# A change to a kernel

A Trainium2 kernel in Tile for eight cores. Each change is traced through the code before it is run; then its result is given, and at the end why.

## The inputs

From the reference program:

~~~python
D_MODEL = 2048
BATCH = 1
SEQ = 256
DEPTH = 1
CHUNK = 64
H_A = 8
DK_A = 128
DV_A = 128
D_A = H_A * DK_A
H_B = 8
DH_B = 128
D_B = H_B * DH_B
N_PAST_CHUNKS = 8
BAND = N_PAST_CHUNKS + 1
REL_FUTURE = CHUNK - 1
REL_PAST = 2 * CHUNK - 1
N_REL = REL_FUTURE + REL_PAST + 1
D_FF = -(-8 * D_MODEL // (3 * 256)) * 256
N_IN = 4 * D_A + 3 * D_B + 2 * D_MODEL
EPS = 1e-6
N_MIXERS = 3
EXPAND = 2
D_INNER = EXPAND * D_MODEL
CHUNK_2 = 128
A_GROUPS = 8
A_GROUP_DIM = D_INNER // A_GROUPS
B_GROUPS = 8
B_GROUP_DIM = D_INNER // B_GROUPS
POOL_WINDOWS = (2, 4, 8, 16)
C_GROUPS = len(POOL_WINDOWS)
C_GROUP_DIM = D_INNER // C_GROUPS
_drawn_inputs = setup_float32
def setup_float32(seed=0):
    out = dict(first_inputs(seed))
    for name, value in second_inputs(seed + 1).items():
        if name != "x":
            out[name + "_2"] = value
    return out
def setup_float32(seed=0):
    import zlib
    import numpy as np
    out = dict(_drawn_inputs(seed))
    spreads = {}
    factors = {'b_gate': 8.0,
     'norm_mix': 5.113,
     'norm_ffn': 15.246,
     'hgrn_lb_logits': 2.679,
     'hgrn_out_gain': 7.382,
     'q_gain': 8.0,
     'k_gain': 8.0,
     'rel_bias': 22.373,
     'a_v_gain_2': 59.624,
     'a_norm_2': 8.0,
     'a_b_s_2': 8.0}
    for name, (base, spread) in spreads.items():
        noise = np.random.default_rng([zlib.crc32(name.encode()), seed]).standard_normal(out[name].shape)
        drawn = base * np.exp(spread * noise) if base else spread * noise
        out[name] = __import__('jax').numpy.asarray(drawn.astype(out[name].dtype))
    for name, factor in factors.items():
        out[name] = (out[name] * factor).astype(out[name].dtype)
    return out
def setup_inputs():
    return {k: jnp.asarray(v).astype(jnp.bfloat16) for k, v in setup_float32(0).items()}
~~~

## The kernel

This version passes the check below. Parts that the changes do not touch are left out, as marked.

~~~python
from contextlib import ExitStack
import numpy as np
import concourse.bass as bass
from concourse import mybir
BF = mybir.dt.bfloat16
F32 = mybir.dt.float32
AF = mybir.ActivationFunctionType
OP = mybir.AluOpType
AX = mybir.AxisListType
ALL = ("core_a", "core_b", "hbm")
EPS = 1e-6
D = 2048
NL = 8
def input_shard_spec():
    return {
        "b_gate": (None, None),
        "norm_ffn": (None, ALL),
        "hgrn_lb_logits": (None, ALL),
        "hgrn_out_gain": (None, ALL),
        "rel_bias": (None, ALL, None),
        "w_proj_a": (None, None, ALL),
        "w_proj_b": (None, None, ALL),
        "w_out": (None, None, ALL),
        "w_ffn_out": (None, ALL, None),
        "a_norm_2": (None, ALL),
        "a_v_gain_2": (None, ALL),
# ... lines 27 to 31 left out
def kernel(tc, ins, outs):
    nc = tc.nc
    groups = [list(range(8))]
    V, S, T, G = nc.vector, nc.scalar, nc.tensor, nc.gpsimd
    pid = nc.sync.partition_id()
    ET = mybir.EngineType
    with ExitStack() as es0:
        def pool(name, bufs=1, kind="sb", **kw):
            f = {"sb": tc.sbuf_pool, "ps": tc.psum_pool}[kind]
            return es0.enter_context(f(name=name, bufs=bufs, **kw))
        cp = pool("const")
        wp = pool("wring", 20)
        b4p = pool("b4", 3)
        dstp = pool("dst")
        ap = pool("act")
        mp = pool("tmp", 2)
        dp = es0.enter_context(tc.tile_pool(name="dram", bufs=1, space=bass.MemoryType.DRAM))
# ... lines 49 to 52 left out
        es0.enter_context(tc.manual_schedule(engines={ET.PE, ET.SP, ET.Activation, ET.DVE, ET.Pool}))
        def shaped(v, shape):
            if len(shape) == 2:
                return v.rearrange("p (a b) -> p a b", a=shape[0])
            if len(shape) == 3:
                return v.rearrange("p (a b c) -> p a b c", a=shape[0], b=shape[1])
            return v
        def b4(name, shape=(8, 256)):
            t = b4p.tile([128, 2064], BF, name=name, tag="b4")
            return shaped(t[:, 0:int(np.prod(shape))], shape)
        def accA():
            return accpA.tile([128, 512], F32, name="accA", tag="accA")
        def accB():
            return accpB.tile([128, 512], F32, name="accB", tag="accB")
        turn = [0]
        def acc():
            turn[0] += 1
            return accA() if turn[0] % 2 else accB()
        def acc2():
            return accp2.tile([128, 512], F32, name="acc2", tag="acc2")
        def tpf():
            return tpp.tile([128, 512], F32, name="tpf", tag="tp")
        def tpb():
            return tpp.tile([128, 1024], BF, name="tpb", tag="tp")
        dst = [dstp.tile([128, 2064], BF, name=f"dst{i}") for i in range(6)]
        vall = [dstp.tile([128, 8, 2], BF, name=f"vall{h}") for h in range(2)]
        def dview(i, shape):
            return shaped(dst[i][:, 0:int(np.prod(shape))], shape)
        cc = es0.enter_context(tc.collective(replica_groups=groups, shared_outs=[d[:] for d in dst + vall], sems=16))
        cursor = [0]
        def exchange(dst_, src, a2a=False):
            sem = cc.sems[cursor[0]]
            cursor[0] += 1
            if a2a:
                n = cc.remote_dma_broadcast_einops(dst_, src, remote_sem=sem, rearrange="R p S f -> S p R f")
            else:
                n = cc.remote_dma_broadcast_einops(dst_, src, remote_sem=sem, repeat="R p f -> S p R f")
            cc.wait_inc(sem, n, acquire=[dst_])
        pending, issued = [], []
        DEPTH = 3
        def gate(ins_):
            pending.append(ins_)
        def dep(d, on):
            tc.add_manual_dep(d.ins, on.ins.name,
                              mybir.DependencyInfo(mybir.DependencyClass.Sync, mybir.DependencyReason.DATA),
                              reason="order")
        def wdma(limit=True, **kw):
            d = nc.sync.dma_start(**kw)
            while pending:
                dep(d, pending.pop())
            return d
        def wtile(shape):
            t = wp.tile([128, 2048], BF, name="w", tag="w")
            return shaped(t[:, 0:int(np.prod(shape))], shape)
        def slot(ds):
            issued.append(ds)
        gm16 = cp.tile([16, 128], BF, name="gm16")
        S.dma_start(out=gm16[:], in_=ins["norm_mix"][0, :].rearrange("(j p) -> j p", p=128))
        x_sb = []
        for h in range(2):
            t = b4(f"x{h}", (D,))
            n = 4 if h == 0 else 2
            for i in range(n):
                sl = slice(i * D // n, (i + 1) * D // n)
                wdma(out=t[:, sl], in_=ins["x"][0, h * 128:(h + 1) * 128, sl])
            x_sb.append(t)
        w_in = ins["w_in"][0, :, :].rearrange("(j p) (s c) -> p j s c", p=128, c=1024)
        wA, wB, wG = [], [], []
        w_g = ins["w_in"][0, :, 7168:11264].rearrange("(j p) (s c) -> p j s c", p=128, c=2048)
        def load_wG(q):
            t = wtile((4, 2, 256))
            for sgm in range(2):
                d = wdma(out=t[:, :, sgm, :], in_=w_g[:, q * 4:q * 4 + 4, sgm, bass.ds(pid * 256, 256)])
            slot(d)
            wG.append(t)
        for q in range(4):
            t = wtile((4, 3, 128))
            for sgm in range(3):
                wdma(out=t[:, :, sgm, :], in_=w_in[:, q * 4:q * 4 + 4, sgm, bass.ds(pid * 128, 128)])
            wA.append(t)
            if q % 2 == 1:
                load_wG(q // 2)
        I32 = mybir.dt.int32
        cst = cp.tile([128, 19 * 128], BF, name="cst")
        ident = cst[:, 0:128]
        anti = cst[:, 128:256]
        suf = cst[:, 256:384]
# ... lines 140 to 143 left out
        identf = cp.tile([128, 128], F32, name="identf")
        ident2 = cp.tile([128, 128], BF, name="ident2")
        tI = mp.tile([128, 128], I32, name="tI", bufs=1)
        pI = mp.tile([128, 128], I32, name="pI", bufs=1)
        dF = mp.tile([128, 128], F32, name="dF", bufs=1)
        sF = mp.tile([128, 128], F32, name="sF", bufs=1)
        xF = mp.tile([128, 128], F32, name="xF", bufs=1)
        wz = cp.tile([128, 512], BF, name="wz")
# ... lines 152 to 157 left out
        def bc_load(ap_, n, name):
            t = cp.tile([128, n], BF, name=name)
            G.dma_start(out=t[:], in_=ap_.partition_broadcast(128))
            return t
        def col_load(ap_, k, name):
            t = cp.tile([128, k], BF, name=name)
            with nc.allow_non_contiguous_dma("small"):
                G.dma_start(out=t[:], in_=ap_.rearrange("(j p) -> p j", p=128))
            f = cp.tile([128, k], F32, name=name + "f")
            return f, t
        lgt = bc_load(ins["hgrn_lb_logits"][:, :].rearrange("a b -> (a b)"), 256, "lgt")
        ext = dp.tile([1, 512], BF, name="ext")
# ... lines 170 to 176 left out
        G.iota(dF[:], pattern=[[1, 128]], base=0, channel_multiplier=-1, allow_small_or_imprecise_dtypes=True)
        G.iota(sF[:], pattern=[[1, 128]], base=-127, channel_multiplier=1, allow_small_or_imprecise_dtypes=True)
        tb = mp.tile([128, 8, 128], BF, name="tb", tag="t2d")[:, 0:7, :]
        G.memset(tb, 0.0)
# ... lines 181 to 183 left out
        nhalf = cp.tile([128, 2], F32, name="nhalf")
        G.memset(nhalf[:], -0.5)
        epst = cp.tile([128, 1], F32, name="epst")
        G.memset(epst[:], EPS)
        onesf = cp.tile([128, 128], F32, name="onesf")
        G.memset(onesf[:], 1.0)
        one1 = cp.tile([128, 1], F32, name="one1")
        G.memset(one1[:], 1.0)
        onesb = cp.tile([128, 1], BF, name="onesb")
        G.memset(onesb[:], 1.0)
        gout = bc_load(ins["hgrn_out_gain"][0, :], 128, "gout")
        qg, qgb = col_load(ins["q_gain"][0, :], 1, "qg")
        kg, kgb = col_load(ins["k_gain"][0, :], 1, "kg")
        brev = cp.tile([128, 256], BF, name="brev")
        e_ap = ext[0:1, 0:256]
        G.dma_start(out=brev[:], in_=bass.AP(tensor=e_ap.tensor, offset=e_ap.offset, ap=[[1, 128], [1, 256]]))
        for q in range(4):
            t = wtile((4, 3, 128))
            for sgm in range(3):
                wdma(out=t[:, :, sgm, :], in_=w_in[:, q * 4:q * 4 + 4, 4 + sgm, bass.ds(pid * 128, 128)])
            wB.append(t)
        wS = wtile((16, 128))
        for q in range(2):
            wdma(out=wS[:, q * 8:q * 8 + 8, :], in_=w_in[:, q * 8:q * 8 + 8, 3, bass.ds(pid * 128, 128)])
        bgt = cp.tile([128, 4], BF, name="bgt")
        with nc.allow_non_contiguous_dma("small"):
            for sgm in range(2):
                wdma(out=bgt[:, 2 * sgm:2 * sgm + 2],
                     in_=ins["b_gate"][0, bass.ds(pid * 256 + sgm * 2048, 256)].rearrange("(j p) -> p j", p=128))
        for q in range(2, 4):
            load_wG(q)
        def limited(d):
            if len(issued) >= DEPTH:
                dep(d, issued[-DEPTH])
        xm = ap.tile([128, 2, 256], BF, name="xm")
        wdma(out=xm[:], in_=ins["x"][0, :, bass.ds(pid * 256, 256)].rearrange("(h p) c -> p h c", p=128))
        wP = []
        for nm in ("w_proj_a", "w_proj_b"):
            t = wtile((8, 256))
            d = wdma(out=t, in_=ins[nm][0, :, :].rearrange("(j p) c -> p j c", p=128))
            limited(d)
            slot(d)
            wP.append(t)
        vgain = cp.tile([128, 512], BF, name="vgain")
        fnorm = cp.tile([128, 256], BF, name="fnorm")
        ws = cp.tile([128, 128], BF, name="ws")
        ganb = cp.tile([128, 2], BF, name="ganb")
        gan = cp.tile([128, 2], F32, name="gan")
        bsb = cp.tile([128, 1], BF, name="bsb")
        bs = cp.tile([128, 1], F32, name="bs")
        def load_late():
            with nc.allow_non_contiguous_dma("small"):
                wdma(out=ganb[:], in_=ins["a_norm_2"][0, :].rearrange("(j p) -> p j", p=128))
                wdma(out=bsb[:], in_=ins["a_b_s_2"][0, 0, :].rearrange("(j p) -> p j", p=128))
            wdma(out=ws[:], in_=ins["a_w_s_2"][0, 0, :, :])
            wdma(out=vgain[:], in_=ins["a_v_gain_2"][0, :].partition_broadcast(128))
            wdma(out=fnorm[:], in_=ins["final_norm_2"][:].partition_broadcast(128))
        wO, wf, wFO, wAI, wAO = [], [], {}, {}, []
        def load_wO(qs_):
            for q in qs_:
                t = wtile((8, 256))
                d = wdma(out=t, in_=ins["w_out"][0, q * 1024:(q + 1) * 1024, :].rearrange("(j p) c -> p j c", p=128))
                limited(d)
                slot(d)
                wO.append(t)
        w_f = ins["w_ffn_in"][0, :, :].rearrange("(j p) (g c) -> p j g c", p=128, g=2)
        FK = (128, 128, 128, 128, 128, 64)
        def load_wf(pc, qs_, gs_=(0, 1)):
            if len(wf) <= pc:
                wf.append([])
            n, nj = (256, 4) if pc == 0 else (448, 2)
            for q in qs_:
                if gs_[0] == 0:
                    wf[pc].append(wtile((nj, 2, n)))
                t = wf[pc][q]
                for g in gs_:
                    d = wdma(out=t[:, :, g, :], in_=w_f[:, q * nj:q * nj + nj, g, bass.ds(pid * 704 + pc * 256, n)])
                    if g == 0:
                        limited(d)
                if gs_[-1] == 1:
                    slot(d)
        def load_FO(ks_):
            for k in ks_:
                t = wtile((2048,))
                d = wdma(out=t[0:FK[k], :], in_=ins["w_ffn_out"][0, k * 128:k * 128 + FK[k], :])
                limited(d)
                slot(d)
                wFO[k] = t
        w_a = ins["a_w_in_2"][0, :, :].rearrange("(j p) (s c) -> p j s c", p=128, c=4096)
        def load_AI(sgm, qs_=range(4)):
            wAI.setdefault(sgm, [])
            for q in qs_:
                t = wtile((4, 512))
                d = wdma(out=t, in_=w_a[:, q * 4:q * 4 + 4, sgm, bass.ds(pid * 512, 512)])
                limited(d)
                slot(d)
                wAI[sgm].append(t)
        def load_AO():
            for k in range(4):
                t = wtile((2048,))
                d = wdma(out=t, in_=ins["a_w_out_2"][0, k * 128:(k + 1) * 128, :])
                limited(d)
                slot(d)
                wAO.append(t)
        def rsqrt(out, mean):
            G.tensor_scalar(out, mean, EPS, None, op0=OP.add)
            G.tensor_tensor(out, out, nhalf[:, 0:out.shape[1]], op=OP.pow)
        def rsqrt_act(out, mean):
            S.activation(out, mean, AF.Ln, bias=epst[:])
            S.activation(out, out, AF.Exp, scale=-0.5)
        def hilo(out, src):
            V.tensor_copy(out[:, 0:1], src)
            V.tensor_tensor(out[:, 1:2], src, out[:, 0:1], op=OP.subtract)
        wps = accB()
        def warm0(n):
            for _ in range(n):
                T.matmul(wps[:], lhsT=wz[:, 0:128], rhs=wz[:], start=True, stop=True)
        S.preload_act_table_set("natural_log_exp_and_others")
        hT = ap.tile([128, 16, 256], BF, name="hT")
        gmixf = cp.tile([128, 16], F32, name="gmixf")
        warm0(5)
        ps = tpb()
        T.transpose(ps[:, 0:16], gm16[:], ident[0:16, 0:16])
        V.tensor_copy(gmixf[:], ps[:, 0:16])
        rx, hrx, rxs, nrx = [], [], [], []
        for h in range(2):
            for j4 in range(4):
                ps = tpb()
                for jj in range(4):
                    j = j4 * 4 + jj
                    T.transpose(ps[:, jj * 128:(jj + 1) * 128], x_sb[h][:, j * 128:(j + 1) * 128], ident)
                warm0(1)
                V.tensor_tensor(hT[:, j4 * 4:j4 * 4 + 4, h * 128:(h + 1) * 128],
# ... lines 317 to 319 left out
            ss = mp.tile([128, 1], F32, name="ssx")
            S.activation(junk, x_sb[h], AF.Square, scale=D ** -0.5, accum_out=ss[:])
            r = cp.tile([128, 1], F32, name=f"rx{h}")
            rsqrt_act(r[:], ss[:])
            rx.append(r)
        lb = cp.tile([128, 128], F32, name="lb")
        omlh = cp.tile([128, 128], F32, name="omlh")
        mx = mp.tile([128, 128], F32, name="lbm", bufs=1)
        e01 = mp.tile([128, 2, 128], F32, name="e01", bufs=1)
        V.tensor_tensor(mx[:], lgt[:, 0:128], lgt[:, 128:256], op=OP.max)
        for i in range(2):
            V.tensor_tensor(e01[:, i, :], lgt[:, i * 128:(i + 1) * 128], mx[:], op=OP.subtract)
        S.activation(e01[:], e01[:], AF.Exp)
        S.preload_act_table_set("silu_and_others")
        V.tensor_tensor(mx[:], e01[:, 0, :], e01[:, 1, :], op=OP.add)
        V.reciprocal(mx[:], mx[:])
        V.tensor_tensor(lb[:], e01[:, 0, :], mx[:], op=OP.mult)
# ... lines 337 to 339 left out
        for h in range(2):
            a = cp.tile([128, 1], F32, name=f"hrx{h}")
            b = cp.tile([128, 1], F32, name=f"rxs{h}")
            V.tensor_scalar(a[:], rx[h][:], 0.5, None, op0=OP.mult)
            V.tensor_scalar(b[:], rx[h][:], 128.0 ** -0.5, None, op0=OP.mult)
            nrx.append(cp.tile([128, 1], F32, name=f"nrx{h}"))
# ... lines 346 to 355 left out
        V.tensor_copy(mask3[:, 0, :], tb[:, 0, :])
        V.tensor_tensor(mask3[:, 1:7, :], tb[:, 1:7, :], tb[:, 0:6, :], op=OP.subtract)
        V.tensor_copy(mask3[:, 7, :], ident)
        V.tensor_scalar(anti, sF[:], 0.0, None, op0=OP.is_equal)
        V.tensor_scalar(identf[:], xF[:], 0.0, None, op0=OP.is_equal)
# ... lines 361 to 363 left out
        qkg = cp.tile([128, 1], F32, name="qkg")
# ... lines 365 to 367 left out
        dg = mp.tile([128, 2, 128], F32, name="dg", bufs=1)
        for h in range(2):
            G.tensor_scalar(dg[:, h, :], identf[:], rx[h][:], None, op0=OP.mult)
        def proj_q(pss, w, n, q):
            for h in range(2):
                for jj in range(4):
                    j = q * 4 + jj
                    T.matmul(pss[h][:, 0:n], lhsT=hT[:, j, h * 128:(h + 1) * 128], rhs=w[q][:, jj, :, :],
                             start=(j == 0), stop=(j == 15))
        gps = [acc2(), acc2()]
        def gates(q, jr=range(4)):
            for jj in jr:
                j = q * 4 + jj
                for i in range(4):
                    T.matmul(gps[i // 2][:, (i % 2) * 256:(i % 2) * 256 + 256],
                             lhsT=wG[q][:, jj, i // 2, (i % 2) * 128:(i % 2) * 128 + 128],
                             rhs=hT[:, j, :], start=(j == 0 and i % 2 == 0), stop=(j == 15), skip_group_check=True)
# ... lines 385 to 390 left out
        th = mp.tile([128, 2, 128], F32, name="th0", tag="u1")
        f = mp.tile([128, 2, 128], F32, name="f", tag="u1")
        lf = mp.tile([128, 2, 128], F32, name="lf", tag="u2")
        lh = mp.tile([128, 2, 2, 128], BF, name="lh", tag="u3")
        kk = mp.tile([128, 2, 128], BF, name="kk", bufs=1)
        qs = mp.tile([128, 2, 128], BF, name="qs", bufs=1)
        gs = mp.tile([128, 2, 128], F32, name="gs", tag="u2")
        vv = mp.tile([128, 2, 128], BF, name="vv", bufs=1)
# ... lines 399 to 414 left out
        kqT = mp.tile([128, 2, 2, 128], BF, name="kqT", tag="u3")
        ps = tpb()
# ... lines 417 to 420 left out
        E = [mp.tile([128, NL, 128], BF, name="E", tag="t2a") for _ in range(2)]
        qt = [mp.tile([128, NL, 128], BF, name="qt", tag="t2b") for _ in range(2)]
        kt = [mp.tile([128, NL, 128], BF, name="kt", tag="t2c") for _ in range(2)]
        sc = [mp.tile([128, NL * 128], BF, name="sc", tag="t2d") for _ in range(2)]
        def decay(h, b2):
            sl = slice(b2 * 512, (b2 + 1) * 512)
            dps = accA()
            T.matmul(dps[:], lhsT=lh[:, 0, h, :], rhs=lev[:, sl], start=True, stop=False)
            T.matmul(dps[:], lhsT=lh[:, 1, h, :], rhs=lev[:, sl], start=False, stop=True)
            S.activation(E[h][:, b2 * 4:b2 * 4 + 4, :], dps[:].rearrange("p (a b) -> p a b", a=4), AF.Exp)
            lo, hi = b2 * 4, b2 * 4 + 4
            kh = min(hi, 7)
            V.tensor_tensor(kt[h][:, lo:kh, :], E[h][:, lo:kh, :],
                            kqT[:, h, 0:1, :].to_broadcast([128, kh - lo, 128]), op=OP.mult)
            V.tensor_tensor(qt[h][:, lo:hi, :], E[h][:, lo:hi, :],
                            kqT[:, h, 1:2, :].to_broadcast([128, hi - lo, 128]), op=OP.mult)
        def scores(h, b2):
            sl = slice(b2 * 512, (b2 + 1) * 512)
            sps = accA()
            for l in range(b2 * 4, b2 * 4 + 4):
                o = sps[:, (l - b2 * 4) * 128:(l - b2 * 4 + 1) * 128]
                if l < 7:
                    T.matmul(o, lhsT=kt[h][:, l, :], rhs=qt[h][:, l, :], start=True, stop=True)
                else:
                    T.matmul(o, lhsT=kqT[:, h, 0, :], rhs=kqT[:, h, 1, :], start=True, stop=True)
            V.tensor_tensor(sc[h][:, sl], sps[:], mask[:, sl], op=OP.mult)
        st = cp.tile([128, 128], BF, name="state")
        ya = mp.tile([128, 2, 128], BF, name="ya", bufs=1)
        ops = []
        def hgrn_o(h):
            if h == 0:
                ob = accA()
                ops.extend([ob[:, 0:128], ob[:, 128:256]])
            o = ops[h]
            if h == 1:
                T.matmul(o, lhsT=qt[1][:, 7, :], rhs=st[:], start=True, stop=False)
            for l in range(8):
                T.matmul(o, lhsT=sc[h][:, l * 128:(l + 1) * 128], rhs=vv[:, h, :], start=(h == 0 and l == 0), stop=(l == 7))
        sso = mp.tile([128, 2], F32, name="sso", bufs=1)
        def hgrn_sq(h):
            jk = mp.tile([128, 128], BF, name="jk")
            S.activation(jk[:], ops[h], AF.Square, scale=128.0 ** -0.5, accum_out=sso[:, h:h + 1])
# ... lines 463 to 465 left out
        ps = tpf()
        rbc = cp.tile([128, 256], F32, name="rbc")
# ... lines 468 to 472 left out
        sp = tpf()
        T.matmul(sp[:, 0:128], lhsT=suf, rhs=lh[:, 0, 0, :], start=True, stop=False)
        T.matmul(sp[:, 0:128], lhsT=suf, rhs=lh[:, 1, 0, :], start=False, stop=True)
        esf = mp.tile([128, 128], BF, name="es", bufs=1)
        S.activation(esf[:], sp[:, 0:128], AF.Exp)
        ks = mp.tile([128, 128], BF, name="ks", bufs=1)
# ... lines 479 to 486 left out
        ssq = mp.tile([128, 2, 2], F32, name="ssqk", bufs=1)
        qk = [mp.tile([128, 2, 128], F32, name="qk", tag="u4") for _ in range(2)]
        vb = [cp.tile([128, 128], BF, name=f"vb{h}") for h in range(2)]
        for h in range(2):
            for i in range(2):
                jk = mp.tile([128, 128], BF, name="jk")
# ... lines 493 to 512 left out
        kTs = cp.tile([128, 256], F32, name="kTs")
        qT = [mp.tile([128, 128], F32, name="qT") for _ in range(2)]
        sg = mp.tile([128, 2, 128], F32, name="sg", tag="u1")
# ... lines 516 to 518 left out
        bg2 = cp.tile([128, 4], F32, name="bg2")
# ... lines 520 to 531 left out
        P = [mp.tile([128, 256], BF, name="P") for _ in range(2)]
        sm = [mp.tile([128, 1], F32, name="sm") for _ in range(2)]
        for h in range(2):
# ... lines 535 to 540 left out
            nm = mp.tile([128, 1], F32, name="nm")
# ... lines 542 to 551 left out
        PT = mp.tile([128, 3, 128], BF, name="PT", bufs=1)
        ps = tpb()
# ... lines 554 to 559 left out
        def y_send(y, name, di):
            msg = ap.tile([128, 2, 128], BF, name=name)
            ps = tpb()
            for h in range(2):
                T.transpose(ps[:, h * 128:(h + 1) * 128], y[:, h, :], ident)
            e = V.tensor_copy(msg[:], ps[:, 0:256].rearrange("p (a b) -> p a b", a=2))
            d = dview(di, (8, 2, 128))
            exchange(d.rearrange("p r a b -> p r (a b)"), msg[:].rearrange("p a b -> p (a b)"))
            return d, e
        gates(2, jr=range(3, 4))
        yb = mp.tile([128, 2, 128], BF, name="yb", bufs=1)
        yaall, _ = y_send(ya, "yamsg", 0)
        op_ = tpf()
        T.matmul(op_[:, 0:128], lhsT=PT[:, 0, :], rhs=vb[0][:], start=True, stop=True)
        T.matmul(op_[:, 128:256], lhsT=PT[:, 1, :], rhs=vb[0][:], start=True, stop=False)
        T.matmul(op_[:, 128:256], lhsT=PT[:, 2, :], rhs=vb[1][:], start=False, stop=True)
        for h in range(2):
            V.tensor_scalar(yb[:, h, :], op_[:, h * 128:(h + 1) * 128], sm[h][:], None, op0=OP.mult)
# ... lines 578 to 584 left out
        gT = ap.tile([128, 4, 256], F32, name="gT")
        S.preload_act_table_set("silu_and_others")
        for i in range(4):
            V.tensor_tensor(gT[:, i, :], gps[i // 2][:, (i % 2) * 256:(i % 2) * 256 + 256], rbc[:], op=OP.mult)
            S.activation(gT[:, i, :], gT[:, i, :], AF.Tanh, bias=bg2[:, i:i + 1], scale=0.5)
        mall, xall, x2all = [None] * 2, [None] * 2, [None] * 2
        mmsg = [ap.tile([128, 2, 128], BF, name=f"mmsg{h}") for h in range(2)]
        x1 = [ap.tile([128, 2, 128], F32, name=f"x1T{h}") for h in range(2)]
        xmsg = [ap.tile([128, 258], BF, name=f"xmsg{h}") for h in range(2)]
        ymsg2 = [ap.tile([128, 258], BF, name=f"ymsgb{h}") for h in range(2)]
        x2 = [ap.tile([128, 2, 128], F32, name=f"x2T{h}") for h in range(2)]
        mA = [mp.tile([128, 2, 128], F32, name="mrg", tag="u4") for _ in range(2)]
        mps = [None, None]
        def mergeA(h, blks=(0, 1)):
            hs = slice(h * 128, (h + 1) * 128)
            if blks[0] == 0:
                mps[h] = acc()
            ps = mps[h]
            for blk in blks:
                for r in range(8):
                    T.matmul(ps[:, blk * 128:(blk + 1) * 128], lhsT=wP[0][:, r, blk * 128:(blk + 1) * 128],
                             rhs=yaall[:, r, h, :], start=(r == 0), stop=(r == 7))
            if blks[-1] == 1:
                V.scalar_tensor_tensor(mA[h][:], gT[:, 0:2, hs], 1.0, ps[:, 0:256].rearrange("p (a b) -> p a b", a=2),
                                       op0=OP.add, op1=OP.mult)
        def mergeB(h):
            hs = slice(h * 128, (h + 1) * 128)
            for blk in range(2):
                ps = acc()
# ... lines 614 to 616 left out
                m = mp.tile([128, 128], F32, name="mb")
                V.scalar_tensor_tensor(m[:], gT[:, 2 + blk, hs], 1.0, ps[:, 0:128], op0=OP.add, op1=OP.mult)
                e = V.tensor_tensor(mmsg[h][:, blk, :], m[:], mA[h][:, blk, :], op=OP.add)
            mall[h] = dview(2 + h, (8, 2, 128))
            exchange(mall[h].rearrange("p r a b -> p r (a b)"), mmsg[h][:].rearrange("p a b -> p (a b)"))
            return e
        def warm(n):
            ps = acc()
            for _ in range(n):
                T.matmul(ps[:], lhsT=ident, rhs=lev[:, 0:512], start=True, stop=True)
        mergeA(0)
        mergeA(1, (0,))
# ... lines 629 to 634 left out
        def send_x(h, msg, src, gain, sq, dst_, di):
            if src is not None:
                V.tensor_tensor(msg[h][:, 0:256].rearrange("p (a b) -> p a b", a=2), src,
                                gain[:].unsqueeze(2).to_broadcast([128, 2, 128]), op=OP.mult)
            sp = tpf()
            for blk in range(2):
                T.matmul(sp[:, 0:1], lhsT=sq[:, blk, :], rhs=onesb[:], start=(blk == 0), stop=(blk == 1))
            V.tensor_copy(msg[h][:, 256:257], sp[:, 0:1])
            e = V.tensor_tensor(msg[h][:, 257:258], sp[:, 0:1], msg[h][:, 256:257], op=OP.subtract)
            dst_[h] = dview(di, (8, 258))
            exchange(dst_[h], msg[h][:])
            return e
        hgain = cp.tile([128, 2], F32, name="hgain")
        V.tensor_scalar(hgain[:], gffn[:], 0.5, None, op0=OP.mult)
        def outp(h, mid=None):
            pss = [acc(), acc()]
            sq = mp.tile([128, 2, 128], BF, name="sq")
            for blk in range(2):
                o = pss[blk][:, 0:128]
                T.matmul(o, lhsT=xm[:, h, blk * 128:(blk + 1) * 128], rhs=ident2[:], start=True, stop=False)
                for j in range(16):
                    T.matmul(o, lhsT=wO[j // 8][:, j % 8, blk * 128:(blk + 1) * 128],
                             rhs=mall[h][:, j // 2, j % 2, :], start=False, stop=(j == 15))
                    if mid and blk == 0 and j == 4:
                        mid()
                S.activation(sq[:, blk, :], o, AF.Square, scale=0.5 * D ** -0.5)
                V.tensor_scalar(xmsg[h][:, blk * 128:(blk + 1) * 128], o, hgain[:, blk:blk + 1], None, op0=OP.mult)
            return sq, pss
        def outp_fin(h, pss):
            for blk in range(2):
                V.tensor_scalar(x1[h][:, blk, :], pss[blk][:, 0:128], 0.5, None, op0=OP.mult)
        warm(2)
        sq0, ps0 = outp(0)
        def mid_x():
            gate(send_x(0, xmsg, None, gffn, sq0, xall, 4))
            load_wf(0, (3,))
            outp_fin(0, ps0)
# ... lines 672 to 677 left out
        load_wf(1, range(8))
        load_FO((5, 0, 1, 2, 3, 4))
        load_late()
        load_AI(1)
        def rstd_all(src, name, act=False):
            s_ = mp.tile([128, 1], F32, name=name + "s")
            V.tensor_reduce(s_[:], src[:, :, 256:258], axis=AX.XY, op=OP.add)
            r = mp.tile([128, 1], F32, name=name)
            (rsqrt_act if act else rsqrt)(r[:], s_[:])
            return r
        part, rcv, sqs = [None] * 2, [None] * 2, [None] * 2
        actT = [ap.tile([128, 6, 128], BF, name=f"actT{h}") for h in range(2)]
        rff = [None, None]
        def xT(src, h, j):
            return src[h][:, j // 2, (j % 2) * 128:(j % 2) * 128 + 128]
        def ffn_a(h):
            rff[h] = rstd_all(xall[h], "r1")
            ps = acc()
            for j in range(16):
                T.matmul(ps[:], lhsT=xT(xall, h, j), rhs=wf[0][j // 4][:, j % 4, :, :], start=(j == 0), stop=(j == 15))
            return ffn_act(h, ps[:, 0:256], ps[:, 256:512], 256)
        def ffn_b(h, p2, js):
            for j in js:
                for g in range(2):
                    T.matmul(p2[g][:, 0:448], lhsT=xT(xall, h, j), rhs=wf[1][j // 2][:, j % 2, g, :],
                             start=(j == 0), stop=(j == 15))
        def ffn_act(h, pg, pu, n):
            sl = mp.tile([128, 448], F32, name="sil", tag="t2a")
            S.activation(sl[:, 0:n], pg, AF.Silu, scale=rff[h][:])
            act = mp.tile([128, 448], BF, name="actf")
            V.scalar_tensor_tensor(act[:, 0:n], pu, rff[h][:], sl[:, 0:n], op0=OP.mult, op1=OP.mult)
            return act
        def ffn_t(h, pc, act):
            n = 256 if pc == 0 else 448
            ps = tpb()
            for i in range(0, n, 128):
                c = min(128, n - i)
                T.transpose(ps[0:c, i:i + 128], act[:, i:i + c], ident)
            if pc == 0:
                V.tensor_copy(actT[h][:, 0:2, :], ps[:, 0:256].rearrange("p (a b) -> p a b", a=2))
            else:
                V.tensor_copy(actT[h][:, 2:5, :], ps[:, 0:384].rearrange("p (a b) -> p a b", a=3))
                V.tensor_copy(actT[h][0:64, 5, :], ps[0:64, 384:512])
        def evac(dst_, g, ps):
            o = dst_[:, 2 * g:2 * g + 2, :].rearrange("p a b -> p (a b)")
            if g == 3:
                S.activation(o[:, 0:224], ps[:, 0:224], AF.Copy)
                return V.tensor_copy(o[:, 224:512], ps[:, 224:512])
            if g % 2 == 0:
                S.activation(o, ps[:], AF.Copy)
                return None
            return V.tensor_copy(o, ps[:])
        def ffn_out(h, act2, mid=None, mid2=None):
            part[h] = b4(f"part{h}")
            rcv[h] = dview(h, (8, 256))
            pss = [acc() for _ in range(4)]
            def mm(g, ks_):
                for k in ks_:
                    T.matmul(pss[g][:], lhsT=actT[h][0:FK[k], k, :], rhs=wFO[k][0:FK[k], g * 512:(g + 1) * 512],
                             start=(k == 0), stop=(k == 4))
            for g in range(4):
                mm(g, (0, 1))
            if act2 is not None:
                ffn_t(h, 1, act2)
            if mid:
                mid()
            for g in range(4):
                mm(g, (5,))
            for g in (0, 1, 2):
                mm(g, (2, 3, 4))
                evac(part[h], g, pss[g])
                if mid2 and g == 0:
                    mid2()
            mm(3, (2, 3, 4))
            e = evac(part[h], 3, pss[3])
            exchange(rcv[h], part[h], a2a=True)
            return e
        def x2_sum(h):
            ps = tpf()
            for blk in range(2):
                for r in range(8):
                    T.matmul(ps[:, blk * 128:(blk + 1) * 128], lhsT=rcv[h][:, r, blk * 128:(blk + 1) * 128], rhs=ident,
                             start=(r == 0), stop=(r == 7))
            V.tensor_tensor(x2[h][:], ps[:, 0:256].rearrange("p (a b) -> p a b", a=2), x1[h][:], op=OP.add)
            sq = mp.tile([128, 2, 128], BF, name="sq")
            S.activation(sq[:], x2[h][:], AF.Square, scale=D ** -0.5)
            sqs[h] = sq
        part2, rcv2 = [None] * 2, [None] * 2
        vmsg = [ap.tile([128, 2], BF, name=f"vmsg{h}") for h in range(2)]
        ygT = [ap.tile([128, 4, 128], BF, name=f"ygT{h}") for h in range(2)]
        ra, hra, vps, us, vst = [None] * 2, [None] * 2, [None] * 2, [None] * 2, [None] * 2
        def a_rstd(h):
            ra[h] = rstd_all(x2all[h], "r2")
            hra[h] = mp.tile([128, 1], F32, name="hr2")
            V.tensor_scalar(hra[h][:], ra[h][:], 0.5, None, op0=OP.mult)
        def aproj(ps, h, sgm, qs_):
            for q in qs_:
                for jj in range(4):
                    j = q * 4 + jj
                    T.matmul(ps[:], lhsT=x2all[h][:, j // 2, (j % 2) * 128:(j % 2) * 128 + 128],
                             rhs=wAI[sgm][q][:, jj, :], start=(j == 0), stop=(j == 15))
        def v_fin(h, pv):
            v_ = mp.tile([128, 512], F32, name="gv", tag="t2a")
            S.activation(v_[:], pv[:], AF.Gelu_apprx_tanh, scale=ra[h][:])
            jk = mp.tile([128, 512], BF, name="jkv", bufs=1)
            vss = mp.tile([128, 1], F32, name="vss")
            S.activation(jk[:], v_[:], AF.Square, scale=4096.0 ** -0.5, accum_out=vss[:])
            hilo(vmsg[h][:], vss[:])
            exchange(vall[h][:], vmsg[h][:])
            vp = mp.tile([128, 512], BF, name="vp", tag="u2")
            V.tensor_tensor(vp[:], v_[:], vgain[:], op=OP.mult)
            vps[h] = vp
        def u_fin(h, pu):
            u = mp.tile([128, 512], F32, name="u", tag="t2b")
            S.activation(u[:], pu[:], AF.Gelu_apprx_tanh, scale=ra[h][:])
            us[h] = u
        def g_fin(h, pg):
            t_ = mp.tile([128, 512], F32, name="th", tag="t2c")
            S.activation(t_[:], pg[:], AF.Tanh, scale=hra[h][:])
            V.scalar_tensor_tensor(t_[:], t_[:], 1.0, pg[:], op0=OP.add, op1=OP.mult)
            V.scalar_tensor_tensor(us[h][:], t_[:], hra[h][:], us[h][:], op0=OP.mult, op1=OP.mult)
        def v_rstd(h):
            vs = mp.tile([128, 1], F32, name="vs")
            V.tensor_reduce(vs[:], vall[h][:], axis=AX.XY, op=OP.add)
            rsqrt(vs[:], vs[:])
            wss = mp.tile([128, 128], BF, name="wss")
            V.tensor_scalar(wss[:], wsT[:], vs[:], None, op0=OP.mult)
            vst[h] = wss
        def mix(h):
            psv = acc2()
            T.matmul(psv[:], lhsT=vst[h][:], rhs=vps[h][:], start=True, stop=True)
            return psv
        def y_fin(h, psv):
            y = mp.tile([128, 512], BF, name="yg", tag="u3")
            V.scalar_tensor_tensor(y[:], psv[:], bs[:], us[h][:], op0=OP.add, op1=OP.mult)
            return y
        def a_t(h, y):
            ps = tpb()
            for i in range(4):
                T.transpose(ps[:, i * 128:(i + 1) * 128], y[:, i * 128:(i + 1) * 128], ident)
            V.tensor_copy(ygT[h][:], ps[:, 0:512].rearrange("p (a b) -> p a b", a=4))
        def a_out(h, mid=None):
            part2[h] = b4(f"part2{h}")
            rcv2[h] = dview(2 + h, (8, 256))
            for g in range(4):
                ps = acc()
                for k in range(4):
                    T.matmul(ps[:], lhsT=ygT[h][:, k, :], rhs=wAO[k][:, g * 512:(g + 1) * 512], start=(k == 0), stop=(k == 3))
                if mid and g == 2:
                    mid()
                evac(part2[h], g, ps)
            exchange(rcv2[h], part2[h], a2a=True)
        fmsg = [ap.tile([128, 258], BF, name=f"fmsg{h}") for h in range(2)]
        fall, fps = [None, None], [None, None]
        def fin_pre(h, bank):
            fps[h] = [bank(), bank()]
            for blk in range(2):
                T.matmul(fps[h][blk][:, 0:128], lhsT=x2[h][:, blk, :], rhs=identf[:], start=True, stop=False)
        def fin_sum(h):
            fss = mp.tile([128, 2], F32, name="fss")
            for blk in range(2):
                o = fps[h][blk][:, 0:128]
                for r in range(8):
                    T.matmul(o, lhsT=ident, rhs=rcv2[h][:, r, blk * 128:(blk + 1) * 128], start=False, stop=(r == 7))
                jk = mp.tile([128, 128], BF, name="jkf")
                S.activation(jk[:], o, AF.Square, scale=D ** -0.5, accum_out=fss[:, blk:blk + 1])
                if blk == 0:
                    V.tensor_tensor(fmsg[h][:, 0:128], o, fnorm[:, 0:128], op=OP.mult)
            V.tensor_tensor(fmsg[h][:, 128:256], fps[h][1][:, 0:128], fnorm[:, 128:256], op=OP.mult)
            V.tensor_tensor(fmsg[h][:, 256:257], fss[:, 0:1], fss[:, 1:2], op=OP.add)
            V.scalar_tensor_tensor(fmsg[h][:, 257:258], fss[:, 0:1], fss[:, 1:2], fmsg[h][:, 256:257],
                                   op0=OP.add, op1=OP.subtract)
            fall[h] = dview(h, (8, 258))
            exchange(fall[h], fmsg[h][:])
        def fin_out(h):
            r = rstd_all(fall[h], "rf", act=True)
            o = b4(f"o{h}")
            for lo, hi, act in ((6, 8, True), (0, 2, False), (2, 4, False), (4, 6, False)):
                oc = o[:, lo:hi, :]
                if act:
                    S.activation(oc, fall[h][:, lo:hi, 0:256], AF.Copy, scale=r[:])
                else:
                    V.tensor_scalar(oc, fall[h][:, lo:hi, 0:256], r[:], None, op0=OP.mult)
                q = nc.scalar if act else nc.sync
                q.dma_start(out=outs[0][0, h * 128:(h + 1) * 128, lo * 256:hi * 256], in_=oc.rearrange("p a b -> p (a b)"))
        a0 = ffn_a(0)
        b0 = ffn_a(1)
# ... lines 865 to 876 left out
        def mid():
            V.tensor_copy(gan[:], ganb[:])
            V.tensor_copy(bs[:], bsb[:])
            x2_sum(0)
        def mid2():
            gated.append(send_x(0, ymsg2, x2[0][:], gan, sqs[0], x2all, 4))
# ... lines 883 to 890 left out
        wsT = cp.tile([128, 128], F32, name="wsT")
        ps = tpb()
        T.transpose(ps[:, 0:128], ws[:], ident)
        V.tensor_copy(wsT[:], ps[:, 0:128])
        a_rstd(0)
# ... lines 896 to 898 left out
        aproj(pv, 0, 1, range(3, 4))
        pu = acc2()
        aproj(pu, 0, 0, range(1))
        e = send_x(1, ymsg2, x2[1][:], gan, sqs[1], x2all, 5)
        gate(e)
        load_AI(2, range(1, 4))
        load_AO()
        v_fin(0, pv)
        aproj(pu, 0, 0, range(1, 4))
        u_fin(0, pu)
        v_rstd(0)
        a_rstd(1)
# ... lines 911 to 913 left out
        v_fin(1, pv)
        pu = acc()
        aproj(pu, 1, 0, range(4))
        u_fin(1, pu)
        v_rstd(1)
        pg = acc()
# ... lines 920 to 939 left out
~~~

## The check

Each version is built for the chip and then run in the instruction-level simulator with its race detector on. The run must end, and the outputs must be finite and agree with the reference within bounds. A version can fail by a data race, a semaphore race, a deadlock, NaN or inf, wrong values, a read of memory that it has not written, or a refusal by the build. The simulator fills memory that was never written with NaN and refuses most reads of bytes that still belong to an earlier tile. Tile gives a tile its slot at its first write; tiles of one tag take their slots in the order in which the code first writes them, while other ready work may be reordered; a deadlock over slots is found when the kernel is built.

## Change 1, to the kernel above

~~~diff
--- before.py
+++ after.py
@@ -4,6 +4,7 @@
 from concourse import mybir
 BF = mybir.dt.bfloat16
 F32 = mybir.dt.float32
+U16 = mybir.dt.uint16
 AF = mybir.ActivationFunctionType
 OP = mybir.AluOpType
 AX = mybir.AxisListType
@@ -74,13 +75,14 @@
             return tpp.tile([128, 512], F32, name="tpf", tag="tp")
         def tpb():
             return tpp.tile([128, 1024], BF, name="tpb", tag="tp")
-        dst = [dstp.tile([128, 2064], BF, name=f"dst{i}") for i in range(6)]
+        dst = [dstp.tile([128, 2080], BF, name=f"dst{i}") for i in range(6)]
         vall = [dstp.tile([128, 8, 2], BF, name=f"vall{h}") for h in range(2)]
         def dview(i, shape):
             return shaped(dst[i][:, 0:int(np.prod(shape))], shape)
         cc = es0.enter_context(tc.collective(replica_groups=groups, shared_outs=[d[:] for d in dst + vall], sems=16))
         cursor = [0]
         def exchange(dst_, src, a2a=False):
+            dst_, src = dst_.bitcast(U16), src.bitcast(U16)
             sem = cc.sems[cursor[0]]
             cursor[0] += 1
             if a2a:
@@ -247,7 +249,6 @@
                 slot(d)
                 wO.append(t)
         w_f = ins["w_ffn_in"][0, :, :].rearrange("(j p) (g c) -> p j g c", p=128, g=2)
-        FK = (128, 128, 128, 128, 128, 64)
         def load_wf(pc, qs_, gs_=(0, 1)):
             if len(wf) <= pc:
                 wf.append([])
@@ -265,8 +266,15 @@
         def load_FO(ks_):
             for k in ks_:
                 t = wtile((2048,))
-                d = wdma(out=t[0:FK[k], :], in_=ins["w_ffn_out"][0, k * 128:k * 128 + FK[k], :])
-                limited(d)
+                if k == 5:
+                    for i in range(2):
+                        d = wdma(out=t[i * 64:i * 64 + 64, 0:1024],
+                                 in_=ins["w_ffn_out"][0, 640:704, i * 1024:i * 1024 + 1024])
+                        if i == 0:
+                            limited(d)
+                else:
+                    d = wdma(out=t, in_=ins["w_ffn_out"][0, k * 128:k * 128 + 128, :])
+                    limited(d)
                 slot(d)
                 wFO[k] = t
         w_a = ins["a_w_in_2"][0, :, :].rearrange("(j p) (s c) -> p j s c", p=128, c=4096)
@@ -291,9 +299,6 @@
         def rsqrt_act(out, mean):
             S.activation(out, mean, AF.Ln, bias=epst[:])
             S.activation(out, out, AF.Exp, scale=-0.5)
-        def hilo(out, src):
-            V.tensor_copy(out[:, 0:1], src)
-            V.tensor_tensor(out[:, 1:2], src, out[:, 0:1], op=OP.subtract)
         wps = accB()
         def warm0(n):
             for _ in range(n):
@@ -639,8 +644,7 @@
             sp = tpf()
             for blk in range(2):
                 T.matmul(sp[:, 0:1], lhsT=sq[:, blk, :], rhs=onesb[:], start=(blk == 0), stop=(blk == 1))
-            V.tensor_copy(msg[h][:, 256:257], sp[:, 0:1])
-            e = V.tensor_tensor(msg[h][:, 257:258], sp[:, 0:1], msg[h][:, 256:257], op=OP.subtract)
+            e = V.tensor_copy(msg[h][:, 256:258].bitcast(F32), sp[:, 0:1])
             dst_[h] = dview(di, (8, 258))
             exchange(dst_[h], msg[h][:])
             return e
@@ -681,7 +685,7 @@
         load_AI(1)
         def rstd_all(src, name, act=False):
             s_ = mp.tile([128, 1], F32, name=name + "s")
-            V.tensor_reduce(s_[:], src[:, :, 256:258], axis=AX.XY, op=OP.add)
+            V.tensor_reduce(s_[:], src[:, :, 256:src.shape[2]].bitcast(F32), axis=AX.XY, op=OP.add)
             r = mp.tile([128, 1], F32, name=name)
             (rsqrt_act if act else rsqrt)(r[:], s_[:])
             return r
@@ -704,20 +708,17 @@
         def ffn_act(h, pg, pu, n):
             sl = mp.tile([128, 448], F32, name="sil", tag="t2a")
             S.activation(sl[:, 0:n], pg, AF.Silu, scale=rff[h][:])
-            act = mp.tile([128, 448], BF, name="actf")
+            act = mp.tile([128, 512], BF, name="actf")
             V.scalar_tensor_tensor(act[:, 0:n], pu, rff[h][:], sl[:, 0:n], op0=OP.mult, op1=OP.mult)
+            if n == 448:
+                V.scalar_tensor_tensor(act[:, 448:512], pu[:, 384:448], rff[h][:], sl[:, 384:448], op0=OP.mult, op1=OP.mult)
             return act
         def ffn_t(h, pc, act):
-            n = 256 if pc == 0 else 448
+            k0, nk = (0, 2) if pc == 0 else (2, 4)
             ps = tpb()
-            for i in range(0, n, 128):
-                c = min(128, n - i)
-                T.transpose(ps[0:c, i:i + 128], act[:, i:i + c], ident)
-            if pc == 0:
-                V.tensor_copy(actT[h][:, 0:2, :], ps[:, 0:256].rearrange("p (a b) -> p a b", a=2))
-            else:
-                V.tensor_copy(actT[h][:, 2:5, :], ps[:, 0:384].rearrange("p (a b) -> p a b", a=3))
-                V.tensor_copy(actT[h][0:64, 5, :], ps[0:64, 384:512])
+            for i in range(nk):
+                T.transpose(ps[:, i * 128:i * 128 + 128], act[:, i * 128:i * 128 + 128], ident)
+            V.tensor_copy(actT[h][:, k0:k0 + nk, :], ps[:, 0:nk * 128].rearrange("p (a b) -> p a b", a=nk))
         def evac(dst_, g, ps):
             o = dst_[:, 2 * g:2 * g + 2, :].rearrange("p a b -> p (a b)")
             if g == 3:
@@ -733,7 +734,7 @@
             pss = [acc() for _ in range(4)]
             def mm(g, ks_):
                 for k in ks_:
-                    T.matmul(pss[g][:], lhsT=actT[h][0:FK[k], k, :], rhs=wFO[k][0:FK[k], g * 512:(g + 1) * 512],
+                    T.matmul(pss[g][:], lhsT=actT[h][:, k, :], rhs=wFO[k][:, g * 512:(g + 1) * 512],
                              start=(k == 0), stop=(k == 4))
             for g in range(4):
                 mm(g, (0, 1))
@@ -741,8 +742,10 @@
                 ffn_t(h, 1, act2)
             if mid:
                 mid()
-            for g in range(4):
-                mm(g, (5,))
+            for g in (0, 2, 1, 3):
+                rows = slice(g // 2 * 64, g // 2 * 64 + 64)
+                T.matmul(pss[g][:], lhsT=actT[h][rows, 5, :], rhs=wFO[5][rows, g % 2 * 512:g % 2 * 512 + 512],
+                         start=False, stop=False)
             for g in (0, 1, 2):
                 mm(g, (2, 3, 4))
                 evac(part[h], g, pss[g])
@@ -780,9 +783,7 @@
             v_ = mp.tile([128, 512], F32, name="gv", tag="t2a")
             S.activation(v_[:], pv[:], AF.Gelu_apprx_tanh, scale=ra[h][:])
             jk = mp.tile([128, 512], BF, name="jkv", bufs=1)
-            vss = mp.tile([128, 1], F32, name="vss")
-            S.activation(jk[:], v_[:], AF.Square, scale=4096.0 ** -0.5, accum_out=vss[:])
-            hilo(vmsg[h][:], vss[:])
+            S.activation(jk[:], v_[:], AF.Square, scale=4096.0 ** -0.5, accum_out=vmsg[h][:].bitcast(F32))
             exchange(vall[h][:], vmsg[h][:])
             vp = mp.tile([128, 512], BF, name="vp", tag="u2")
             V.tensor_tensor(vp[:], v_[:], vgain[:], op=OP.mult)
@@ -798,7 +799,7 @@
             V.scalar_tensor_tensor(us[h][:], t_[:], hra[h][:], us[h][:], op0=OP.mult, op1=OP.mult)
         def v_rstd(h):
             vs = mp.tile([128, 1], F32, name="vs")
-            V.tensor_reduce(vs[:], vall[h][:], axis=AX.XY, op=OP.add)
+            V.tensor_reduce(vs[:], vall[h][:].bitcast(F32), axis=AX.XY, op=OP.add)
             rsqrt(vs[:], vs[:])
             wss = mp.tile([128, 128], BF, name="wss")
             V.tensor_scalar(wss[:], wsT[:], vs[:], None, op0=OP.mult)
@@ -827,14 +828,14 @@
                     mid()
                 evac(part2[h], g, ps)
             exchange(rcv2[h], part2[h], a2a=True)
-        fmsg = [ap.tile([128, 258], BF, name=f"fmsg{h}") for h in range(2)]
+        fmsg = [ap.tile([128, 260], BF, name=f"fmsg{h}") for h in range(2)]
         fall, fps = [None, None], [None, None]
         def fin_pre(h, bank):
             fps[h] = [bank(), bank()]
             for blk in range(2):
                 T.matmul(fps[h][blk][:, 0:128], lhsT=x2[h][:, blk, :], rhs=identf[:], start=True, stop=False)
         def fin_sum(h):
-            fss = mp.tile([128, 2], F32, name="fss")
+            fss = fmsg[h][:, 256:260].bitcast(F32)
             for blk in range(2):
                 o = fps[h][blk][:, 0:128]
                 for r in range(8):
@@ -844,15 +845,12 @@
                 if blk == 0:
                     V.tensor_tensor(fmsg[h][:, 0:128], o, fnorm[:, 0:128], op=OP.mult)
             V.tensor_tensor(fmsg[h][:, 128:256], fps[h][1][:, 0:128], fnorm[:, 128:256], op=OP.mult)
-            V.tensor_tensor(fmsg[h][:, 256:257], fss[:, 0:1], fss[:, 1:2], op=OP.add)
-            V.scalar_tensor_tensor(fmsg[h][:, 257:258], fss[:, 0:1], fss[:, 1:2], fmsg[h][:, 256:257],
-                                   op0=OP.add, op1=OP.subtract)
-            fall[h] = dview(h, (8, 258))
+            fall[h] = dview(h, (8, 260))
             exchange(fall[h], fmsg[h][:])
         def fin_out(h):
             r = rstd_all(fall[h], "rf", act=True)
             o = b4(f"o{h}")
-            for lo, hi, act in ((6, 8, True), (0, 2, False), (2, 4, False), (4, 6, False)):
+            for lo, hi, act in ((6, 8, True), (0, 3, False), (3, 6, False)):
                 oc = o[:, lo:hi, :]
                 if act:
                     S.activation(oc, fall[h][:, lo:hi, 0:256], AF.Copy, scale=r[:])
~~~

### Trace

1. The hunks in order.
 - `U16` is a new dtype name.
 - `dst` tiles go from 2064 to 2080 bf16 columns, six tiles.
 - `exchange` views both sides as uint16.
 - `FK` goes away; `load_FO` loads k=5 as two half-width pieces, on partitions 0:64 and 64:128, in the "w" ring.
 - `hilo` goes away.
 - `send_x` writes one fp32 into `msg` columns 256:258.
 - `rstd_all` reduces `src[:, :, 256:src.shape[2]]` as fp32.
 - `ffn_act` widens "actf" to 512 columns and repeats the last 64 columns.
 - `ffn_t` transposes whole 128-column blocks into `actT`.
 - `ffn_out` runs k=5 as 64-row matmuls, in the order 0, 2, 1, 3.
 - `v_fin` and `v_rstd` carry one fp32 through `vmsg` and `vall`.
 - `fmsg` has 260 columns, `fss` lives inside it, and `fall` is (8, 260).
 - `fin_out` uses three chunks instead of four.

2. Does the larger view fit? `dview(h, (8, 260))` takes 8*260 = 2080 columns of `dst[i]`, exactly the new width. `dview(4, (8, 258))` takes 2064. Each `dst` tile goes from 4128 to 4160 bytes, 192 bytes over six. "actf" adds 128 bytes in each of two slots, while "vss" and "fss" disappear. The growth is a few hundred bytes and the total cannot be formed from the printed lines.

3. Does `bitcast(U16)` alter what the exchange moves? bf16 and uint16 both have 2 bytes, so the shapes survive: (p, 8, 256) against (p, 8, 256) for the all-to-all, and (p, 8, 258) from (p, 258) for a broadcast. Source and destination change together, so there is no cast. `acquire=[dst_]` still names the same bytes, and `cursor` still takes one semaphore per call. The number and order of calls are unchanged, so each wait keeps its own increments.

4. Are the fp32 views aligned? In `msg[h][:, 256:258]` the offset is 512 bytes and the row is 516 bytes, 129 words. On the receiving side block r puts its word at 516*r + 512: 512 for r=0, 2576 for r=4, 4124 for r=7, all multiples of 4. `dst` rows of 4160 bytes hold 1040 words. For `fall` the word pair starts at 520*r + 512: 512, 2592, 4152, all multiples of 4, the last pair ending at 4160. `vall` of 8 by 2 bf16 becomes 8 by 1 fp32, with a step of one word. The Trainium skill's SBUF page asks for a start at a multiple of the element size, and that holds everywhere here.

5. Do writer and reader of each statistic agree? `send_x` now writes the fp32 sum itself with `V.tensor_copy(msg[h][:, 256:258].bitcast(F32), sp[:, 0:1])`, PSUM fp32 to SBUF. `rstd_all` reads [128, 8, 1] fp32 for the 258-column views and sums eight cores' values. The old hi and lo columns summed to the same number. Columns 0:256 stay bf16, and `xT` reads only those. The returned `e` is now the copy, which is still the last vector write before the exchange, so `gate` keeps its meaning.

6. For `fall`, `fss = fmsg[h][:, 256:260].bitcast(F32)` is [128, 2]. Loop blk=0 accumulates into word 0 and blk=1 into word 1. Then `256:src.shape[2]` is 256:260, giving [128, 8, 2] fp32, and the XY sum adds 16 partials. The exchange source covers all 260 columns: 0:128 and 128:256 from the vector engine, 256:260 from the scalar engine. All are written before the exchange, and Tile orders it behind both engines by the accesses. The scalar writes and the vector writes are disjoint bytes. Nothing reads unwritten columns.

7. For `vmsg`, `accum_out=vmsg[h][:].bitcast(F32)` writes all 4 bytes of the [128, 2] bf16 tile as one fp32. `v_rstd` reads `vall` as eight fp32 values. The accumulator output is fp32, so precision only improves over the hi/lo pair. The junk output `jk` stays bf16 as an ordinary output.

8. k=5 load: piece i=0 fills partitions 0:64 with rows 640:704, columns 0:1024; piece i=1 fills partitions 64:128 with the same rows, columns 1024:2048. Both land in tile columns 0:1024. Is `limited` on the first piece alone a hole? It only paces the queue; data dependencies come from the tile accesses, and the slot is taken at the first piece's write. The last `d` goes to `slot`, so the count of `issued` entries stays at one per tile. A gate pending at that point would fall on the first piece, as it would have fallen on the single load.

9. Activation side: with n=448, `act[:, 0:448]` holds channels 256..703 and `act[:, 448:512]` repeats `pu[:, 384:448]` times `sl[:, 384:448]`, channels 640..703. One PSUM tensor and one SBUF tensor enter, which VectorE allows. `ffn_t` for pc=1 has k0=2, nk=4: i=0 gives k=2, i=2 gives k=4, and i=3 transposes columns 384:512, so `actT[:, 5, :]` carries channels 640..703 on partitions 0:64 and again on 64:128. For pc=0, nk=2 reads only columns 0:256, which were written. PSUM columns reach 512 bf16, 1 KiB of the tile.

10. Matmul side: g=0 uses rows 0:64, columns 0:512; g=2 uses rows 64:128, columns 0:512, which hold output columns 1024:1536; g=1 uses rows 0:64, columns 512:1024; g=3 uses rows 64:128, columns 512:1024, which hold 1536:2048. Each matches its g. Both operands start at partition 0 or at 64, legal row positions.

11. Does the pairing of row tiles collide in PSUM? The Trainium skill's PSUM page warns that different row tiles may not write one bank at the same time. The neighbours are `pss[0]` from rows 0:64 and `pss[2]` from rows 64:128, then `pss[1]` and `pss[3]`: four live tiles, hence four banks. Before them come 128-row matmuls or transposes, which need both row halves; after them `mm(0, (2, 3, 4))` is 128 rows again. No bank sees two half-array tiles.

12. Accumulation: `mm(g, (0, 1))` starts each bank at k=0, k=5 adds with `start=False`, and k=4 carries the stop. Each sum holds k=0..5 once. `actT[h][:, k, :]` for k=0..4 is fully written on 128 partitions, as is `wFO[k]`.

13. Is a removed name still used? The printed remainder calls neither `FK` nor `hilo`; the left-out lines cannot be judged.

14. `fin_out` covers 6:8, 0:3 and 3:6, all eight blocks once. The vector chunks go out on the sync queue and the scalar chunk on its own queue, each reading its own columns of `o`.

15. Weighing: no fault followed from the trace. The riskiest new access is the 64-row matmul pair on `wFO[5]` and `actT[:, 5, :]`. It closes through `rows = slice(g // 2 * 64, g // 2 * 64 + 64)`, the duplicated columns `act[:, 448:512]`, and separate banks. The forecast is a pass.

Verdict before the run: it passes the check (chance of passing: 85 in 100).

### Result

The version passed the check.

## Why change 1 passed

A near version produced NaN or inf:

~~~text
concourse.bass_interp.WorkerFailure: Worker process crashed during simulation: 2 (exit code 1), 3 (exit code 1), 5 (exit code 1), 6 (exit code 1), 7 (exit code 1)
Worker 2 raised bass_rust.NonfiniteError: xmsg0_818 has 1 nan elements, 0.0030281007751937986%
(The other workers' errors are in this exception's `raised`, and on stderr.)
~~~

From that version to this one (the hunks that bear on the fault; 5 others are left out):

~~~diff
--- before.py
+++ after.py
@@ -5,4 +5,5 @@
 BF = mybir.dt.bfloat16
 F32 = mybir.dt.float32
+U16 = mybir.dt.uint16
 AF = mybir.ActivationFunctionType
 OP = mybir.AluOpType
@@ -82,4 +83,5 @@
         cursor = [0]
         def exchange(dst_, src, a2a=False):
+            dst_, src = dst_.bitcast(U16), src.bitcast(U16)
             sem = cc.sems[cursor[0]]
             cursor[0] += 1
~~~

The place most likely to break is the statistic in the message row. `send_x` writes one fp32 through `msg[h][:, 256:258].bitcast(F32)` into a bf16 tile. Read as bf16, column 256 or 257 is only half of a float, and the low half is arbitrary mantissa bits. If its exponent field is all ones with a nonzero mantissa, it is a bf16 NaN although the sum is finite.

The near version writes the same fp32 (the printed hunks leave `send_x` alone) but `exchange` passes the tile on as bf16. The message names `xmsg0` with 1 NaN element: 128 × 258 = 33024, and 1/33024 is the printed 0.0030281%. The message gives no column, but if the sum is finite it is the low half, since the high half keeps the sum's own exponent field.

The line that prevents this is `dst_, src = dst_.bitcast(U16), src.bitcast(U16)`, since integers have no NaN. Receivers rebuild the float with `bitcast(F32)` in `rstd_all`. The same line covers `ymsg2`, `vmsg` and `fmsg`. The k=5 hunks act after `xmsg0` is sent and do not bear on it.

The rule, a finiteness check at the operand's dtype, comes from the message, which counts over bf16 elements, and from the pass with the uint16 view. A same-dtype copy moves the bits unchanged, so harm on a chip is unlikely; not run.

The trace in hindsight. Step 3 decided it, but only in part: it showed that the uint16 view keeps shapes, bytes and counts, and did not say that it keeps a float's halves from being checked as bf16. Steps 4 to 7 rightly followed the fp32 word from writer to reader. Step 15 put the greatest risk on "the 64-row matmul pair", while the near run points to the exchange of split floats.

One sentence of step 5 is too strong: the old hi and lo columns, two bf16 values, summed only approximately to the fp32 number, as step 7 implies when it says that precision improves; the verdict does not turn on it. Step 11 relies on "four live tiles, hence four banks", and the pool lines of `accA` and `accB` are left out; step 13 leaves other uses of `FK` and `hilo` open. The pass settles both for the simulator; on a chip, not run.

To carry over. When a float32 is packed into a bf16 tile, check the dtype under which each transfer reads those bytes: a half viewed as bf16 can be NaN to the simulator, and an integer view avoids that.
